# A change to a kernel

A Trainium2 kernel in raw Bass. Each change is traced through the code before it is run; then its result is given, and at the end why.

## The inputs

From the reference program:

~~~python
D_MODEL = 1024
BATCH = 1
SEQ = 256
DEPTH = 1
D_FF = 2816
HEAD_DIM = 64
NSA_HEADS = 8
NSA_KV_GROUPS = 2
NSA_HPG = NSA_HEADS // NSA_KV_GROUPS
CMP_BLOCK = 32
CMP_STRIDE = 16
CMP_HIDDEN = 256
SEL_BLOCK = 64
SEL_TOP_N = 16
SEL_Q_BLOCK = 64
WINDOW = 512
WIN_Q_BLOCK = 128
FOX_HEADS = 8
FOX_Q_BLOCK = 128
MEM_LEN = 256
MEM_HEADS = 4
MEM_HEAD_DIM = D_MODEL // MEM_HEADS
NUM_BUCKETS = 32
MAX_DISTANCE = 128
RMS_EPS = 1e-6
NEG_INF = -1e30
FORCE_BONUS = 1e4
NSA_Q = NSA_HEADS * HEAD_DIM
NSA_KV = NSA_KV_GROUPS * HEAD_DIM
FOX_W = FOX_HEADS * HEAD_DIM
IN_SPLITS = (NSA_Q, NSA_KV, NSA_KV, NSA_KV, NSA_KV, NSA_KV, NSA_KV, 3 * NSA_HEADS,
             FOX_W, FOX_W, FOX_W, FOX_HEADS, D_MODEL, D_MODEL)
IN_WIDTH = NSA_Q + 6 * NSA_KV + 3 * NSA_HEADS + 3 * FOX_W + FOX_HEADS + 2 * D_MODEL
DEPTH_2 = 2
N_A_LAYERS = DEPTH_2 // 2
N_B_LAYERS = DEPTH_2 - N_A_LAYERS
RWKV_HEADS = D_MODEL // HEAD_DIM
GN_EPS = 64e-5
N_Q_HEADS = D_MODEL // HEAD_DIM
N_KV_HEADS = 2
def setup_inputs(seed=0):
    out = dict(first_inputs(seed))
    for name, value in second_inputs(seed + 1).items():
        if name != "x":
            out[name + "_2"] = value
    return out
def setup_inputs(seed=0):
    import zlib
    import numpy as np
    out = dict(_drawn_inputs(seed))
    spreads = {}
    factors = {'ffn1_norm': 4.266,
     'mix_norm': 4.044,
     'cmp_pos_k': 4.257,
     'mem_q_norm': 8.0,
     'mem_kv_norm': 8.0,
     'ffn2_norm': 5.422,
     'ln_mix_2': 2.677,
     'a_w1_2': 8.0,
     'a_w2_2': 8.0,
     'a_gn_g_2': 5.337,
     'a_gn_b_2': 4.672,
     'kv_norm_2': 8.0,
     'k_gain_2': 8.0,
     'b_q_gain_2': 8.0,
     'b_sinks_2': 45.44}
    for name, (base, spread) in spreads.items():
        noise = np.random.default_rng([zlib.crc32(name.encode()), seed]).standard_normal(out[name].shape)
        drawn = base * np.exp(spread * noise) if base else spread * noise
        out[name] = __import__('jax').numpy.asarray(drawn.astype(out[name].dtype))
    for name, factor in factors.items():
        out[name] = (out[name] * factor).astype(out[name].dtype)
    return out
~~~

## The kernel

This version passes the check below. Parts that the changes do not touch are left out, as marked.

~~~python
from contextlib import ExitStack
import numpy as np
import concourse.bass as bass
from concourse import mybir
P = 128
SEQ = 256
TT = SEQ // P
D = 1024
KC = D // P
HD = 64
D_FF = 2816
D_FF2 = 4 * D
HEADS = 8
# ... lines 14 to 16 left out
NCMP = SEQ // CMP_STRIDE - 1
# ... lines 18 to 23 left out
RMS_EPS = 1e-6
# ... lines 25 to 27 left out
RING = 4
# ... lines 29 to 43 left out
FIRST = {}
# ... lines 45 to 48 left out
TILES = _at
# ... lines 50 to 65 left out
    out, at = {}, 0
    for name, width in table:
# ... lines 68 to 73 left out
class Signal:
    def __init__(self, handle):
        self.handle, self.total, self.base = handle, 0, 0
    def one(self, n=1):
        self.total += n
        return self.handle, n
    def at(self, k):
        assert self.base + k > 0
        return self.handle, self.base + k
class Parts:
    pass
class Unit:
    def __init__(self, keys, scores, combine, values, store, sink=None, gate=None):
        self.keys, self.scores, self.combine, self.values, self.store = keys, scores, combine, values, store
        self.sink, self.gate = sink, gate
class Chain:
    def __init__(self, eng, signal):
        self.eng, self.steps = eng, signal
    def done(self, ins):
        ins.then_inc(*self.steps.one())
        self.eng.wait_ge(self.steps.handle, self.steps.total)
def build(nc, a, out, stop=None):
    ctx = ExitStack()
    with ctx:
# ... lines 98 to 100 left out
        def sig(name):
            if name not in signals:
                signals[name] = Signal(ctx.enter_context(nc.semaphore(name)))
            return signals[name]
        def sb(stack, name, shape, dtype=F32):
            return stack.enter_context(nc.sbuf_tensor(name, shape, dtype))
# ... lines 107 to 111 left out
        e.sig, e.sb, e.stage, e.pair = sig, sb, stage, pair
# ... lines 113 to 116 left out
        e.const = sb(ctx, "const_sb", [P, CONST_N])
        e.small = sb(ctx, "small_sb", [P, SMALL_N])
        e.stat = sb(ctx, "stat", [P, 8])
        e.ps = ctx.enter_context(nc.psum_tensor("ps", [P, 8, 512], F32))
        e.loaded = [Signal(ctx.enter_context(nc.semaphore(f"tile_loaded{i}"))) for i in range(RING)]
# ... lines 122 to 133 left out
            mixer_section(e, stop)
            first.close()
        stages = [
            ("load", lambda: load_stage(e)),
# ... lines 138 to 155 stand in the diff
def const(e, name):
    lo, hi = CONST_AT[name]
    return e.const[:, lo:hi]
def place_in_cut(g):
    return g - sum(r < g for r in RAW)
def feed(e, sp, upto):
    last = min(TILES, upto + RING)
    while e.issued < last:
# ... lines 164 to 171 left out
def multiplied(e, eng, g, half=1):
# ... lines 173 to 176 left out
    tile, before = CUT[n // 2], n - SPLIT
# ... lines 178 to 183 left out
def heads_after(e, act, done):
    while may_split(e.hi_issued, done):
        n = e.hi_issued
        tile, before = CUT[n // 2], n - SPLIT
# ... lines 188 to 191 left out
        act.activation(e.w_hi[:, n % SPLIT, :], e.ring[:, tile % RING, span(n % 2, HALF)],
                       ACT.Copy).then_inc(e.tile_hi.handle, 1)
        e.hi_issued += 1
def rests_after(e, dve, done):
    while may_split(e.lo_issued, done):
        n = e.lo_issued
        dve.wait_ge(e.tile_hi.handle, n + 1)
        dve.tensor_tensor(e.w_lo[:, n % SPLIT, :], e.ring[:, CUT[n // 2] % RING, span(n % 2, HALF)],
                          e.w_hi[:, n % SPLIT, :].bitcast(F32), ALU.subtract).then_inc(e.tile_lo.handle, 1)
# ... lines 201 to 225 left out
def span(n, width):
    return slice(n * width, (n + 1) * width)
# ... lines 228 to 243 left out
def row_to_natural(e, pe, g, src, k0, bank0, first, last):
    for k in range(2):
        w = arrived(e, pe, g, k)
        for t in range(TT):
            for half in range(2):
                mm = product(pe, e.ps[:, bank0 + 2 * t + half, :], cut(src, ALL, k0 + k, span(t, P)),
                             cut(w, ALL, span(half, 512)), first and k == 0, last and k == 1)
        mm.then_inc(*e.tile_done.one())
def add_residual(e, dve, bank0, scale):
    for t in range(TT):
# ... lines 254 to 263 stand in the diff
        t, half = n // 2, n % 2
        return ALL, slice(4 * half, 4 * half + 4), span(t, P)
    if act is not None:
        for n in range(4):
            act.wait_ge(*scaled.at(n + 1))
            act.activation(dst[0][place(n)], tmp[:, n], ACT.Copy).then_inc(*headed.one())
        return
    for n in range(5):
        if n < 4:
            dve.wait_ge(*turned.at(n + 1))
            dve.tensor_tensor(tmp[:, n], e.ps[:, n, :].rearrange("p (k n) -> p k n", k=4), factor(n % 2, n // 2),
                              ALU.mult).then_inc(*scaled.one())
# ... lines 276 to 335 stand in the diff
    nc = e.nc
    steps = width // 256
    per = 3 if gated else 2
    g0 = FIRST[section]
    depth = 3
    act_done, whole_ready, hi_ready, hidden_ready = (
        e.sig(x) for x in ("gate_ready", "hidden_whole_ready", "hidden_hi_ready", "hidden_ready"))
    def up_tile(j, which):
        return g0 + (per - 1) * j + max(j - LAG, 0) + which
    def down_tile(j):
        return g0 + (per - 1) * min(j + LAG + 1, steps) + j
    with nc.Block() as block, ExitStack() as stack:
        hid = e.pair(stack, "hidden", [P, depth * 2, SEQ])
        whole = e.sb(stack, f"hidden_whole{nc.next_id()}", [P, 2, 2 * SEQ])
        tmp = e.sb(stack, f"gate{nc.next_id()}", [P, 2, 2 * SEQ])
# ... lines 351 to 354 left out
        def _(sp):
            feed(e, sp, g0 + per * steps)
# ... lines 357 to 371 left out
        def _(act):
            for j in range(steps):
# ... lines 374 to 376 left out
                act.activation(tmp[:, j % 2, :], e.ps[:, 2 * (j % 2), :],
                               ACT.Silu if gated else ACT.Relu).then_inc(*act_done.one())
                heads_before(e, act, up_tile(j, per - 2) + 1)
                act.wait_ge(*whole_ready.at(j + 1))
                act.activation(slot(hid[0], j), whole[:, j % 2, :], ACT.Copy).then_inc(*hi_ready.one())
# ... lines 382 to 386 left out
        def _(dve):
            for j in range(steps):
# ... lines 389 to 395 left out
                dve.tensor_tensor(whole[:, j % 2, :], e.ps[:, 2 * (j % 2) + 1, :] if gated else tmp[:, j % 2, :],
                                  tmp[:, j % 2, :], ALU.mult).then_inc(*whole_ready.one())
                dve.wait_ge(*hi_ready.at(j + 1))
                dve.tensor_tensor(slot(hid[1], j), whole[:, j % 2, :], slot(hid[0], j).bitcast(F32),
                                  ALU.subtract).then_inc(*hidden_ready.one())
                if j + 1 < steps:
# ... lines 402 to 408 stand in the diff
    by = {"scalar": e.sig("act_evacuated"), "vector": e.sig("dve_evacuated")}
    counts, order = {"scalar": 0, "vector": 0}, []
    for job in jobs:
        counts[job[3]] += 1
        order.append(counts[job[3]])
    def evacuate_all(eng, kind):
        for n, (g, _, _, who, evacuate) in enumerate(jobs):
# ... lines 416 to 419 left out
    with nc.Block() as block:
        @block.sync
        def _(sp):
            feed(e, sp, jobs[-1][0] + 1)
        @block.tensor
        def _(pe):
            for n, (g, product, src, _, _) in enumerate(jobs):
                if n >= 8:
                    pe.wait_ge(*by[jobs[n - 8][3]].at(order[n - 8]))
                product(e, pe, g, src, n % 8)
        @block.scalar
        def _(act):
            evacuate_all(act, "scalar")
        @block.vector
        def _(dve):
            evacuate_all(dve, "vector")
def out_stage(e, section, src):
    e.stage()
    g0 = FIRST[section]
    with e.nc.Block() as block:
        @block.sync
        def _(sp):
            feed(e, sp, g0 + 4)
# ... lines 443 to 449 stand in the diff
                heads_before(e, act, g0 + i + 1)
        @block.vector
# ... lines 452 to 458 stand in the diff
    loaded, shared, stored, table_done, cmp_done, copied = (
        e.sig(x) for x in ("load0", "shared_loaded", "load1", "bias_row_ready", "cmp_bias_ready", "bias_row_copied"))
    with nc.Block() as block, ExitStack() as stack:
        buckets = e.sb(stack, "bucket_sb", [BUCKETS + 1, 1024])
# ... lines 463 to 465 left out
        def _(sp):
            a = e.a
            sp.dma_start(buckets[:, :], e.a.buckets).then_inc(*loaded.one(16))
            sp.dma_start(table[:, :], e.a.table).then_inc(*loaded.one(16))
            sp.dma_start(e.flip[:, :], e.a.flip).then_inc(*loaded.one(16))
            sp.dma_start(e.x[:, :, :], a.x.rearrange("(t p) d -> p t d", p=P)).then_inc(*shared.one(16))
            sp.dma_start(e.const[:, 0:CONST_WIDE], a.const[:, 0:CONST_WIDE]).then_inc(*shared.one(16))
            sp.dma_start(e.const[0:RH, CONST_WIDE:], a.const[0:RH, CONST_WIDE:]).then_inc(*shared.one(16))
            sp.dma_start(e.small[:, :], a.small).then_inc(*shared.one(16))
            feed(e, sp, 0)
            sp.wait_ge(*shared.at(64))
        @block.scalar
        def _(act):
            act.wait_ge(*copied.at(1))
            act.dma_start(e.f_dram, row[:, :]).then_inc(*stored.one(16))
            act.wait_ge(*stored.at(16))
            act.dma_start(e.bias[:, :, :], bass.AP(e.f_dram.tensor, 0, [[1, P], [512, HEADS], [1, SEQ]])).then_inc(*e.bias_back.one(16))
        @block.tensor
        def _(pe):
            pe.wait_ge(*loaded.at(48))
            pe.matmul(e.ps[0:HEADS, 0, :], table[:, :], buckets[:, 512:1024], start=True,
                      stop=True).then_inc(*table_done.one())
            for t in range(TT):
                for c in range(NCMP):
                    at = t * P - CMP_STRIDE * c - (CMP_BLOCK - 1) + 255
                    n = (t * NCMP + c) * HEADS
                    mm = pe.matmul(e.ps[:, 1, n:n + HEADS], buckets[:, at:at + P], table[:, :], start=True, stop=True)
            mm.then_inc(*cmp_done.one())
        @block.vector
        def _(dve):
            dve.wait_ge(*table_done.at(1))
            dve.tensor_copy(row[:, :], e.ps[0:HEADS, 0, :]).then_inc(*copied.one())
            dve.wait_ge(*cmp_done.at(1))
# ... lines 499 to 515 stand in the diff
        row = e.sb(stack, "final_row", [P, D])
        scratch = e.sb(stack, "final_squares", [P, TT, D])
        @block.sync
        def _(sp):
# ... lines 520 to 525 stand in the diff
            act.wait_ge(*mean.at(1))
            act.activation(e.stat[:, 4:6], e.stat[:, 2:4], ACT.Sqrt).then_inc(*root.one())
# ... lines 528 to 533 stand in the diff
            dve.wait_ge(*root.at(1))
            link.done(dve.reciprocal(e.stat[:, 6:8], e.stat[:, 4:6]))
            dve.wait_ge(*row_loaded.at(16))
            for t in range(TT):
                dve.scalar_tensor_tensor(out=e.x[:, t, :], in0=e.x[:, t, :], scalar=e.stat[:, 6 + t:7 + t],
                                         in1=row[:, :], op0=ALU.mult, op1=ALU.mult)
# ... lines 540 to 542 left out
def attention_stage(e, units, fillers=(), hT=None, wide=False):
# ... lines 544 to 552 left out
    with nc.Block() as block, ExitStack() as stack:
# ... lines 554 to 556 left out
        stat = e.sb(stack, f"lane_stats{tag}", [P, 2, 6, 4])
# ... lines 558 to 563 left out
            def _(sp):
                feed(e, sp, last_tile + 1)
        @block.tensor
        def _(pe):
            for step in range(n + 3):
# ... lines 569 to 579 left out
                if 0 <= u < n:
# ... lines 581 to 584 left out
                    for lane in range(4):
                        for kb in range(blocks):
                            at = (lane * blocks + kb) * P
                            tr = pe.transpose(e.ps[:, 4 + at // 512, at % 512:at % 512 + P],
                                              s[:, u % DEPTH, lane, kb * P:(kb + 1) * P], const(e, "ident"))
                    tr.then_inc(*turned.one())
# ... lines 591 to 601 left out
        def _(act):
            for step in range(n + 2):
# ... lines 604 to 612 left out
                if step < len(fillers):
                    g, dst = fillers[step]
                    tile_after(e, act, g)
                    act.activation(dst, e.ps[:, 7, :], ACT.Copy).then_inc(*filled.one())
                u = step - 2
                if u >= 0:
                    act.wait_ge(*turned.at(u + 1))
                    if u >= 2:
                        act.wait_ge(*values_ready.at(2 * (u - 1)))
                    width = 4 * units[u].keys
                    src = e.ps[:, 4:6, :].rearrange("p b n -> p (b n)")[:, 0:width]
                    act.activation(pT[:, u % 2, 0:width], src, ACT.Copy).then_inc(*copied.one())
        @block.vector
        def _(dve):
            link = Chain(dve, dve_chain)
            for step in range(n + 3):
                if step < n:
                    dve.wait_ge(*scores_ready.at(step + 1))
                    if step >= DEPTH:
                        dve.wait_ge(*turned.at(step - DEPTH + 1))
# ... lines 633 to 641 left out
                    else:
# ... lines 643 to 646 left out
                        dve.tensor_tensor(two(st[:, 4, :]), sink, two(st[:, 0, :]),
                                          ALU.add).then_inc(*max_ready.one())
# ... lines 649 to 668 left out
                if 0 <= u < n:
                    dve.wait_ge(*values_ready.at(2 * (u + 1)))
                    units[u].store(link, out_ap(u)).then_inc(*stored.one())
def mixer_section(e, stop):
    nc = e.nc
# ... lines 674 to 680 stand in the diff
        m.vsw = e.sb(stack, "v_sel_win", [P, TT, 2 * P])
        m.qf = e.sb(stack, "q_fox", [P, 4, SEQ])
        m.kf = e.sb(stack, "k_fox", [P, 4, SEQ])
        m.vf = e.sb(stack, "v_fox", [P, TT, 512])
# ... lines 685 to 706 left out
def mixer_projections(e, m):
    g = FIRST["mix"]
    flat = lambda v: v.rearrange("p m n -> p (m n)")
    def to_pairs(act, bank):
        for kind in range(2):
            for group in range(GROUPS):
                src = bank[group * HD:(group + 1) * HD, kind * SEQ:(kind + 1) * SEQ]
                act.activation(m.pairs_kv[kind][0:HD, group, :], src, ACT.Copy)
                last = act.activation(m.pairs_kv[kind][HD:P, group, 0:SEQ - 1], src[:, 1:SEQ], ACT.Copy)
        return last
    def copy_to(dst, scale=1.0):
# ... lines 718 to 734 left out
def misc_stage(e, m):
    e.stage()
    nc = e.nc
    gates_done, natural_ready, logits_done, z_ready, exp_done, ln_ready, ln_done, chain, act_chain = (
        e.sig(x) for x in ("gate_logits_ready", "logits_copied", "forget_logits_ready", "forget_z_ready", "forget_exp_done",
                           "forget_ln_in", "forget_ln_done", "dve_step", "act_step"))
# ... lines 741 to 743 left out
    with nc.Block() as block, ExitStack() as stack:
        @block.sync
        def _(sp):
            feed(e, sp, FIRST["gate_first"] + 1)
        natural = e.sb(stack, "forget_natural", [P, TT, HEADS])
        @block.tensor
        def _(pe):
# ... lines 751 to 758 left out
            for t in range(TT):
                tr = pe.transpose(e.ps[0:HEADS, 0, span(t, P)], natural[:, t, :], const(e, "ident"))
# ... lines 761 to 802 left out
def compress_stage(e, m):
    e.stage()
    nc = e.nc
    g0 = FIRST["cmp"]
    NB = GROUPS * NCMP
    (filled, hidden_turned, hidden_copied, blocks_ready, gelu_done, kc_done, vc_done, kc_copied, scores_done, sub_ready, exp_done, weights_ready,
     turned, chain) = (e.sig(x) for x in (
         "filler_copied", "cmp_hidden_turned", "cmp_hidden_copied", "blocks_ready", "cmp_gelu_done", "cmp_k_ready", "cmp_v_ready", "cmp_k_copied", "scores_ready",
         "max_ready", "sums_ready", "weights_ready", "weights_turned", "dve_step"))
    with nc.Block() as block, ExitStack() as stack:
# ... lines 813 to 819 left out
        def _(sp):
            feed(e, sp, g0 + 4 + FILLERS)
        @block.tensor
        def _(pe):
# ... lines 824 to 836 left out
            for kind in range(2):
                pe.wait_ge(*gelu_done.at(kind + 1))
                for mt in range(2):
                    tr = pe.transpose(e.ps[:, 2, (2 * kind + mt) * 32:(2 * kind + mt) * 32 + NB],
# ... lines 841 to 861 left out
            for t in range(TT):
                for h in range(HEADS):
                    tr = pe.transpose(e.ps[0:NCMP, h // 2, (h % 2) * SEQ + t * P:(h % 2) * SEQ + (t + 1) * P],
# ... lines 865 to 867 left out
        def _(act):
            for kind in range(2):
                tile_after(e, act, g0 + 2 * kind + 1)
                act.activation(natural[:, kind, :], e.ps[0:NB, kind, 0:256], ACT.Gelu_apprx_tanh).then_inc(*gelu_done.one())
            for n in range(FILLERS):
                tile_after(e, act, g0 + 4 + n)
                act.activation(m.ab[:, 2 * n + 2:2 * n + 4, :].rearrange("p m n -> p (m n)"), e.ps[:, 7, :],
                               ACT.Copy).then_inc(*filled.one())
            act.wait_ge(*sub_ready.at(1))
            act.activation(pc[:, :, :, :].rearrange("p t h c -> p (t h c)"),
                           pc[:, :, :, :].rearrange("p t h c -> p (t h c)"), ACT.Exp).then_inc(*exp_done.one())
            heads_after(e, act, 2 * (g0 + 4 + FILLERS))
        @block.vector
        def _(dve):
            link = Chain(dve, chain)
            for kind in range(2):
                pos = small(e, "pos_k" if kind == 0 else "pos_v")
                for half in range(2):
                    src = m.pairs_kv[kind][:, :, 16 * half:16 * half + 240].rearrange("p g (c s) -> p s g c", s=16)[:, 0:16:2]
# ... lines 887 to 988 left out
def up_stage(e, m):
    e.stage()
    nc = e.nc
    g0 = FIRST["up"]
    sig_done, y_done, headed, chain = (e.sig(x) for x in ("sigmoid_done", "y_done", "x_hi_ready", "dve_step"))
    flat = lambda v: v.rearrange("p m n -> p (m n)")
    with nc.Block() as block, ExitStack() as stack:
# ... lines 996 to 998 left out
        def _(sp):
            feed(e, sp, g0 + 4)
        @block.scalar
        def _(act):
            heads_before(e, act, g0 + 1)
            for n in range(4):
                for half in range(2):
                    v = flat(m.ab[:, 8 * half + 2 * n:8 * half + 2 * n + 2, :])
                    act.activation(v, v, ACT.Sigmoid).then_inc(*sig_done.one())
            for n in range(4):
                heads_before(e, act, g0 + n + 1)
                act.wait_ge(*y_done.at(n + 1))
                act.activation(flat(m.hT[0][:, 2 * n:2 * n + 2, :]), y[:, n % 2, :], ACT.Copy).then_inc(*headed.one())
        @block.tensor
        def _(pe):
            for n in range(4):
                if n >= 2:
                    pe.wait_ge(*y_done.at(n - 1))
                for mt in range(2):
                    w = chunks_of(arrived(e, pe, g0 + n, mt))
                    for which, src in enumerate((m.o_nsa, m.o_fox)):
                        for k in range(4):
                            mm = product(pe, e.ps[:, 2 * (n % 2) + which, span(mt, SEQ)],
                                         cut(w, ALL, 4 * which + k, ALL), cut(src, ALL, k, ALL), k == 0, k == 3)
                    mm.then_inc(*e.tile_done.one())
        @block.vector
        def _(dve):
            link = Chain(dve, chain)
            def rest(n):
                dve.wait_ge(*headed.at(n + 1))
                dve.tensor_tensor(flat(m.hT[1][:, 2 * n:2 * n + 2, :]), y[:, n % 2, :],
                                  flat(m.hT[0][:, 2 * n:2 * n + 2, :]).bitcast(F32), ALU.subtract)
            for n in range(4):
# ... lines 1032 to 1038 left out
                dve.tensor_tensor(y[:, n % 2, :], y[:, n % 2, :], part[:, n % 2, :], ALU.add).then_inc(*y_done.one())
            rest(3)
def memory_section(e, stop):
    nc = e.nc
    with ExitStack() as stack:
        km = e.sb(stack, "k_mem", [P, KC, SEQ])
        vm = e.sb(stack, "v_mem", [P, TT, D])
        qm = e.sb(stack, "q_mem", [P, KC, SEQ])
# ... lines 1047 to 1054 stand in the diff
            return lambda dve, bank: dve.tensor_copy(vm[:, :, n * 256:(n + 1) * 256], bank.rearrange("p (t n) -> p t n", t=TT))
        project_stage(e, [(FIRST["memk"] + n, col_to_T, memT, "scalar", to(km, n)) for n in range(4)]
                      + [(FIRST["memv"] + n, col_to_natural, memT, "vector", natural(n)) for n in range(4)]
                      + [(FIRST["memq"] + n, col_to_T, hT, "scalar", to(qm, n)) for n in range(4)])
        attention_stage(e, [memory_unit(e, t, qm, km, vm, om) for t in range(TT)], wide=True)
        out_stage(e, "memo", om)
def load_mem_stage(e, mem):
    e.stage()
    loaded = e.sig("load0")
    with e.nc.Block() as block:
        @block.sync
        def _(sp):
            sp.dma_start(mem[:, :, :], e.a.mem.rearrange("(t p) d -> p t d", p=P)).then_inc(*loaded.one(16))
            sp.wait_ge(*loaded.at(16))
# ... lines 1069 to 1090 left out
def rwkv_section(e, stop):
    with ExitStack() as stack:
# ... lines 1093 to 1095 left out
        w.v = e.sb(stack, "v_rwkv", [P, TT, D])
        w.bonus = e.sb(stack, "bonus", [P, TT, RH])
        with ExitStack() as inner:
            w.h, w.xx = big(inner, "h", "xx")
# ... lines 1100 to 1106 stand in the diff
        w.before, w.bT, w.kmT = big(stack, "before", "bT", "kmT")
        with ExitStack() as inner:
            w.cum, w.ep, w.em = big(inner, "cum", "ep", "em")
            w.AR = e.sb(inner, "AR", [P, PAIRS, NCH, 2, C])
# ... lines 1111 to 1123 left out
def rwkv_projections(e, w):
    e.stage()
    nc = e.nc
    (xx_ready, xs_ready, headed, split, evacuated, lora_in, lora_hidden, lora_out, lora_copied, tail_loaded) = (
        e.sig(x) for x in ("token_shift_ready", "xs_ready", "x_hi_ready", "mixed_ready", "act_evacuated",
                           "lora_in_done", "lora_hidden_ready", "lora_out_done", "lora_out_copied", "load0"))
    mu = small(e, "mu").rearrange("p (n k) -> p n k", n=6)
    xs = [(w.gT, w.aT, w.ldT)[n % 3] for n in range(6)]
# ... lines 1132 to 1134 left out
    with nc.Block() as block:
        @block.sync
        def _(sp):
            sp.dma_start(w.g2_tail[:, :], e.a.g2_tail).then_inc(*tail_loaded.one(16))
            feed(e, sp, g_lora + 2)
        @block.vector
        def _(dve):
# ... lines 1142 to 1147 left out
            def rest(n):
                dve.wait_ge(*headed.at(n + 1))
                dve.tensor_tensor(w.mixed[n % 2][1][:, :, :], xs[n][:, :, :],
                                  w.mixed[n % 2][0][:, :, :].bitcast(F32), ALU.subtract).then_inc(*split.one())
# ... lines 1152 to 1255 left out
     bonus_done, chain) = (e.sig(x) for x in (
         "cum_ready", "cum_prev_ready", "decays_ready", "kk_ready", "kk_squared", "kk_sums_done", "kk_clamped",
         "root_ready", "kk_inverse_ready", "kk_inverse_spread", "rk_ready", "bonus_done", "dve_step"))
    all2 = lambda v: v[:, :, :].rearrange("p m n -> p (m n)")
    over = lambda name: small(e, name).unsqueeze(2).to_broadcast([P, KC, SEQ])
    before, cum, ep, em = w.before, w.cum, w.ep, w.em
# ... lines 1262 to 1306 left out
        def _(act):
            act.wait_ge(*kk_ready.at(1))
            act.activation(sq, w.bT[:, :, :], ACT.Square).then_inc(*squared.one())
            act.wait_ge(*sums_done.at(1))
            act.activation(inv[:, 0, :], e.ps[0:RH, 0, 0:SEQ], ACT.Sqrt).then_inc(*root.one())
            act.wait_ge(*cum_ready.at(1))
            act.activation(all2(ep), all2(cum), ACT.Exp).then_inc(*exps.one())
            act.activation(all2(em), all2(cum), ACT.Exp, scale=-1.0).then_inc(*exps.one())
            act.wait_ge(*prev_ready.at(1))
            act.activation(all2(before), all2(before), ACT.Exp).then_inc(*exps.one())
# ... lines 1317 to 1345 left out
    v.tmp = flat(w.em)
# ... lines 1347 to 1349 left out
def rwkv_grams(e, w):
# ... lines 1351 to 1353 left out
    k_done, b_done, turned, copied = (e.sig(x) for x in ("gram_k_done", "gram_b_done", "bk_turned", "bk_copied"))
    read = e.sig("gram_read")
    stored, loaded, solved, restored = (e.sig(x) for x in ("load1", "load0", "inverse_ready", "load2"))
    mask = const(e, "gram_mask").unsqueeze(1).to_broadcast([P, PAIRS, 2 * C])
    with nc.Block() as block:
        @block.tensor
        def _(pe):
# ... lines 1361 to 1371 left out
            for n in range(8):
                src = (w.bT, w.kmT)[n // 4]
# ... lines 1374 to 1376 left out
                for k in range(4):
                    tr = pe.transpose(e.ps[:, bank, k * P:(k + 1) * P], src[:, 4 * half + k, t * P:(t + 1) * P], const(e, "ident"))
# ... lines 1379 to 1397 left out
        def _(act):
            for n in range(8):
                dst = (v.b_nat, v.k_nat)[n // 4]
                t, half = (n % 4) // 2, n % 2
                act.wait_ge(*turned.at(n + 1))
                act.activation(dst[:, t, half * 512:(half + 1) * 512], e.ps[:, 4 + n if n < 4 else n - 4, :], ACT.Copy)
# ... lines 1404 to 1435 left out
    half = base
    while half < C:
        for at in range(0, C, 2 * half):
# ... lines 1439 to 1450 left out
def rwkv_chunks(e, w):
    e.stage()
    v = rwkv_views(w)
    both = lambda name: (e.sig(name + "_even"), e.sig(name + "_odd"))
    z_ready, z_done, chain, loaded = (e.sig(x) for x in ("state_ready", "state_done", "dve_step", "load0"))
    w_done, w_copied, u_done, u_copied, y_done, y_copied = (
        both(x) for x in ("rhs_done", "rhs_copied", "u_done", "u_copied", "y_done", "y_copied"))
# ... lines 1458 to 1481 left out
        def _(sp):
            for ch in range(NCH):
                q, b = ch % 4, ch // 4
                sp.dma_start(v.invT[q * C:(q + 1) * C, b, :, :], e.t_dram[ch].rearrange("h j i -> j h i")).then_inc(
                    *(inverses if ch else inverse0).one(16))
            lo, hi = ROWS_AT["gn_g"][0], ROWS_AT["gn_b"][1]
            sp.dma_start(w.before[:, :, :].rearrange("p m n -> p (m n)"), e.a.rows[:, lo:hi]).then_inc(*loaded.one(16))
            sp.wait_ge(*inverse0.at(16))
            sp.wait_ge(*inverses.at(16 * (NCH - 1)))
            sp.wait_ge(*loaded.at(16))
# ... lines 1492 to 1543 left out
        def _(act):
            copy = lambda dst, src: act.activation(dst, src, ACT.Copy)
            for ch in range(NCH):
                copy_rhs(act, copy, 0, ch)
                copy_u(act, copy, 0, ch)
                if ch % 4 == 3:
                    copy_y(act, copy, 0, ch)
# ... lines 1551 to 1568 left out
def rwkv_group_norm(e, w, dst):
    e.stage()
    (centred, squared, var_ready, root, y_ready, turned, chain) = (
        e.sig(x) for x in ("y_centred", "squares_summed", "mean_ready", "root_ready", "x_normed", "x_turned", "dve_step"))
# ... lines 1573 to 1576 left out
    gain = flat(w.before)[:, 0:D].unsqueeze(1).to_broadcast([P, TT, D])
    shift = flat(w.before)[:, D:2 * D].unsqueeze(1).to_broadcast([P, TT, D])
    with e.nc.Block() as block, ExitStack() as stack:
        st = e.sb(stack, "gn_stats", [P, 5, NH])
        tmp = e.sb(stack, "y_gated_whole", [P, 4, 4, P])
# ... lines 1582 to 1584 left out
        def _(dve):
# ... lines 1586 to 1589 left out
            dve.tensor_tensor(y, y, over(1), ALU.subtract).then_inc(*centred.one())
            bonus = w.bonus[:, :, :].rearrange("p t h -> p (t h)").unsqueeze(2).to_broadcast([P, NH, HD])
            dve.tensor_tensor(heads(w.kmT), heads_of_v(w), bonus, ALU.mult)
            dve.wait_ge(*squared.at(1))
            link.done(dve.tensor_reduce(st[:, 2, :], heads(w.aT), AX, ALU.add))
            dve.tensor_scalar(st[:, 2, :], st[:, 2, :], 1.0 / HD, GN_EPS, ALU.mult, ALU.add).then_inc(*var_ready.one())
            dve.wait_ge(*root.at(1))
# ... lines 1597 to 1600 left out
            dve.tensor_tensor(flat(w.bT), flat(w.bT), flat(w.kmT), ALU.add).then_inc(*y_ready.one())
            split_scaled(e, None, dve, gate, dst, tmp)
        @block.scalar
        def _(act):
            act.wait_ge(*centred.at(1))
            act.activation(flat(w.aT), flat(w.bT), ACT.Square).then_inc(*squared.one())
            act.wait_ge(*var_ready.at(1))
            act.activation(st[:, 3, :], st[:, 2, :], ACT.Sqrt).then_inc(*root.one())
            split_scaled(e, act, None, gate, dst, tmp)
        @block.tensor
        def _(pe):
            pe.wait_ge(*y_ready.at(1))
            for n in range(4):
                t, half = n // 2, n % 2
                for k in range(4):
                    tr = pe.transpose(e.ps[:, n, k * P:(k + 1) * P],
                                      tokens(w.bT)[:, t, (4 * half + k) * P:(4 * half + k + 1) * P], const(e, "ident"))
                tr.then_inc(*turned.one())
def heads_of_v(w):
    return w.v[:, :, :].rearrange("p t (h d) -> p (t h) d", d=HD)
def swa_section(e, stop):
    nc = e.nc
    with ExitStack() as stack:
        s = Parts()
        s.q = e.sb(stack, "q_swa", [P, PAIRS + 1, SEQ])
# ... lines 1626 to 1633 stand in the diff
def swa_projections(e, s, kvT, hT):
    e.stage()
    g_kv, g_q = FIRST["kv"], FIRST["wq"]
    (raw, squared, sums_done, mean_ready, root, inv_ready, spread, sinks_loaded, chain) = (
        e.sig(x) for x in ("qk_copied", "qk_squared", "qk_sums_done", "mean_ready", "root_ready", "qk_inverse_ready",
                           "qk_inverse_spread", "load0", "dve_step"))
    head_sum = const(e, "head_sum").rearrange("p (m n) -> p m n", m=PAIRS)
    head_back = const(e, "head_back").rearrange("p (m n) -> p m n", m=PAIRS)
    flat = lambda v: v.rearrange("p m n -> p (m n)")
    with e.nc.Block() as block, ExitStack() as stack:
# ... lines 1644 to 1646 left out
        def _(sp):
            sp.dma_start(s.sinks[:, :], e.a.rows[:, slice(*ROWS_AT["sinks"])]).then_inc(*sinks_loaded.one(16))
            feed(e, sp, g_q + 4)
            sp.wait_ge(*sinks_loaded.at(16))
        @block.tensor
        def _(pe):
# ... lines 1653 to 1664 left out
            pe.wait_ge(*squared.at(1))
            pe.matmul(e.ps[0:RH, 7, 0:SEQ], head_sum[:, 0, :], sq[:, PAIRS, :], start=True, stop=True)
            for pair in range(PAIRS):
                if pair % 2 == 0:
                    pe.wait_ge(*squared.at(pair // 2 + 2))
# ... lines 1670 to 1680 left out
        def _(act):
            tile_after(e, act, g_kv)
            act.activation(s.q[:, PAIRS, :], e.ps[:, 0, 0:SEQ], ACT.Copy).then_inc(*raw.one())
            act.activation(sq[:, PAIRS, :], e.ps[:, 0, 0:SEQ], ACT.Square).then_inc(*squared.one())
            act.activation(s.v[:, :, :], e.ps[:, 5, 0:SEQ].rearrange("p (t n) -> p t n", t=TT), ACT.Copy).then_inc(*raw.one())
            for n in range(4):
                tile_after(e, act, g_q + n)
                act.activation(flat(s.q[:, 2 * n:2 * n + 2, :]), e.ps[:, 1 + n, :], ACT.Copy).then_inc(*raw.one())
                act.activation(flat(sq[:, 2 * n:2 * n + 2, :]), e.ps[:, 1 + n, :], ACT.Square).then_inc(*squared.one())
            act.wait_ge(*mean_ready.at(1))
            act.activation(inv[:, 1], inv[:, 0], ACT.Sqrt).then_inc(*root.one())
# ... lines 1692 to 1740 left out
    for at in range(0, len(columns), 256):
        yield w[:, columns[at:at + 256]].reshape(KC, P, 2, P).transpose(1, 2, 0, 3).reshape(P, TILE)
def row_tiles(w):
    for at in range(0, w.shape[0], 256):
# ... lines 1745 to 1752 left out
    half = n_heads // 2
# ... lines 1754 to 1767 left out
    at, start = {}, 0
    for name, width in (("q_n", 512), ("k_c", 128), ("v_c", 128), ("k_s", 128), ("v_s", 128), ("k_w", 128),
                        ("v_w", 128), ("g", 24), ("q_f", 512), ("k_f", 512), ("v_f", 512), ("f", 8),
                        ("ga", D), ("gb", D)):
        at[name] = np.arange(start, start + width)
# ... lines 1773 to 1778 left out
        for half in range(2):
# ... lines 1780 to 1818 left out
    for name, width in SMALL:
# ... lines 1820 to 1827 left out
        for half in range(2):
# ... lines 1829 to 1870 left out
    a.x, a.mem, a.stream, a.small, a.const = (aps[n] for n in ("x", "mem", "stream", "small", "const"))
# ... lines 1872 to 1876 left out
~~~

## The check

Each version is built for the chip and then run in the instruction-level simulator with its race detector on. The run must end, and the outputs must be finite and agree with the reference within bounds. A version can fail by a data race, a semaphore race, a deadlock, NaN or inf, wrong values, a read of memory that it has not written, or a refusal by the build. The simulator fills memory that was never written with NaN and refuses most reads of bytes that still belong to an earlier tile. The race detector takes semaphore waits and drains, with what follows from them, as order. Queue order serves between TensorE's matmuls and transposes, except in the row-tile case below; on another engine it does not order a compute instruction's write after an earlier compute instruction's read, whatever the distance. It also counts as data races, when nothing orders them, two engines on one PSUM bank and 32-partition quadrant, reads included; two matmuls from different row tiles of one tiling mode into one bank and quadrant; and two Pool instructions in which different Q7 cores both read or both write the same 16 partitions, the cores being counted from each operand's start partition. A wait on an engine's compute instruction covers its earlier compute instructions. Most reads of SBUF or PSUM bytes last written under another tensor's name are refused, padding included.

## Change 1, to the kernel above

~~~diff
--- before.py
+++ after.py
@@ -138,18 +138,18 @@
             ("ffn1", lambda: ffn_stage(e, "ffn1", "ffn1_norm", D_FF, True)),
             ("mixer", mixer),
             ("memory", lambda: memory_section(e, stop)),
-            ("ffn2", lambda: ffn_stage(e, "ffn2", "ffn2_norm", D_FF, True)),
+            ("ffn2", lambda: ffn_stage(e, "ffn2", "ffn2_norm", D_FF, True, 1.0)),
             ("final", lambda: final_norm_stage(e)),
             ("rwkv", lambda: rwkv_section(e, stop)),
-            ("mlp1", lambda: ffn_stage(e, "mlp1", "ln_mlp0", D_FF2, False)),
+            ("mlp1", lambda: ffn_stage(e, "mlp1", "ln_mlp0", D_FF2, False, 1.0)),
             ("swa", lambda: swa_section(e, stop)),
-            ("mlp2", lambda: ffn_stage(e, "mlp2", "ln_mlp1", D_FF2, False)),
+            ("mlp2", lambda: ffn_stage(e, "mlp2", "ln_mlp1", D_FF2, False, 1.0)),
         ]
         for name, make in stages:
             make()
             if stop and (stop == name or stop.startswith(name + ".")):
                 break
-        store_stage(e)
+        store_stage(e, 0.5 if stop in ("ffn1", "ffn2") else None if stop in ("final", "load") else 1.0)
 def small(e, name):
     lo, hi = SMALL_AT[name]
     return e.small[:, lo:hi]
@@ -254,10 +254,11 @@
         for half in range(2):
             xs = e.x[:, t, half * 512:(half + 1) * 512]
             if scale == 1.0:
-                dve.tensor_tensor(xs, e.ps[:, bank0 + 2 * t + half, :], xs, ALU.add)
+                last = dve.tensor_tensor(xs, e.ps[:, bank0 + 2 * t + half, :], xs, ALU.add)
             else:
-                dve.scalar_tensor_tensor(out=xs, in0=e.ps[:, bank0 + 2 * t + half, :], scalar=scale, in1=xs,
-                                         op0=ALU.mult, op1=ALU.add)
+                last = dve.scalar_tensor_tensor(out=xs, in0=e.ps[:, bank0 + 2 * t + half, :], scalar=scale, in1=xs,
+                                                op0=ALU.mult, op1=ALU.add)
+    return last
 def split_scaled(e, act, dve, factor, dst, tmp, whole=None):
     turned, scaled, headed = e.sig("x_turned"), e.sig("x_scaled"), e.sig("x_hi_ready")
     def place(n):
@@ -276,60 +277,96 @@
         if n >= 1:
             dve.wait_ge(*headed.at(n))
             dve.tensor_tensor(dst[1][place(n - 1)], tmp[:, n - 1], dst[0][place(n - 1)].bitcast(F32), ALU.subtract)
-def norm_stage(e, gain, src=None, dst=None, plain=False):
+class NormJob:
+    def __init__(self, outs, src=None):
+        self.outs, self.src = outs, src
+def norm_stage(e, jobs, residual=None):
     e.stage()
     nc = e.nc
-    src = e.x if src is None else src
-    squares, mean, root, normed, turned, chain = (
-        e.sig(n) for n in ("squares_summed", "mean_ready", "root_ready", "x_normed", "x_turned", "dve_step"))
-    g = small(e, gain)
-    factor = lambda half, t: g[:, 4 * half:4 * half + 4].unsqueeze(2).to_broadcast([P, 4, P])
+    added, squares, mean, diag_ready, turned, headed, chain = (
+        e.sig(n) for n in ("residual_added", "squares_summed", "mean_ready", "diagonal_ready", "x_turned",
+                           "x_hi_ready", "dve_step"))
+    root = e.sig("root_ready")
+    units = [(j, t) for j in range(len(jobs)) for t in range(TT)]
+    source = lambda j: e.x if jobs[j].src is None else jobs[j].src
     with nc.Block() as block, ExitStack() as stack:
-        xn = e.sb(stack, f"xn{nc.next_id()}", [P, TT, D])
-        tmp = None if plain else e.sb(stack, f"x_scaled{nc.next_id()}", [P, 4, 4, P])
+        squared = e.sb(stack, f"squares{nc.next_id()}", [P, D])
+        diag = e.sb(stack, f"diagonals{nc.next_id()}", [P, len(units), P])
+        stat = e.sb(stack, f"norm_stats{nc.next_id()}", [P, 4, len(units)])
+        def turned_chunk(j, k):
+            return e.ps[:, 4 * j + k // 2, span(k % 2, SEQ)]
         @block.scalar
         def _(act):
-            for t in range(TT):
-                act.activation(xn[:, t, :], src[:, t, :], ACT.Square,
-                               accum_out=e.stat[:, t:t + 1]).then_inc(*squares.one())
-            act.wait_ge(*mean.at(1))
-            act.activation(e.stat[:, 4:6], e.stat[:, 2:4], ACT.Sqrt).then_inc(*root.one())
+            def square(n):
+                j, t = units[n]
+                if residual is not None and j == 0:
+                    act.wait_ge(*added.at(t + 1))
+                if n >= 1:
+                    act.wait_ge(*squares.at(n))
+                act.activation(squared[:, :], source(j)[:, t, :], ACT.Square,
+                               accum_out=stat[:, 0, n:n + 1]).then_inc(*squares.one())
+            for n in range(len(units)):
+                square(n)
+                act.wait_ge(*mean.at(n + 1))
+                act.activation(stat[:, 2, n:n + 1], stat[:, 1, n:n + 1], ACT.Sqrt).then_inc(*root.one())
             heads_after(e, act, e.tile_done.total)
-            if not plain:
-                split_scaled(e, act, None, factor, dst, tmp)
+            for j, job in enumerate(jobs):
+                for b in range(4):
+                    act.wait_ge(*turned.at(4 * j + b + 1))
+                    for gain, dst, plain in job.outs:
+                        for k in (2 * b, 2 * b + 1):
+                            last = act.activation((dst if plain else dst[0])[:, k, :], turned_chunk(j, k), ACT.Copy,
+                                                  scale=small(e, gain)[:, k:k + 1])
+                    last.then_inc(*headed.one())
         @block.vector
         def _(dve):
             link = Chain(dve, chain)
-            dve.wait_ge(*squares.at(TT))
-            dve.tensor_scalar(e.stat[:, 2:4], e.stat[:, 0:2], 1.0 / D, RMS_EPS, ALU.mult,
-                              ALU.add).then_inc(*mean.one())
-            dve.wait_ge(*root.at(1))
-            link.done(dve.reciprocal(e.stat[:, 6:8], e.stat[:, 4:6]))
-            for t in range(TT):
-                dve.tensor_scalar(xn[:, t, :], src[:, t, :], e.stat[:, 6 + t:7 + t], None,
-                                  ALU.mult).then_inc(*normed.one())
-            if plain:
-                for n in range(4):
-                    t, half = n // 2, n % 2
-                    dve.wait_ge(*turned.at(n + 1))
-                    dve.tensor_tensor(dst[:, 4 * half:4 * half + 4, span(t, P)],
-                                      e.ps[:, n, :].rearrange("p (k n) -> p k n", k=4), factor(half, t), ALU.mult)
-            else:
-                split_scaled(e, None, dve, factor, dst, tmp)
+            def add(t):
+                for half in range(2):
+                    xs = e.x[:, t, span(half, 512)]
+                    if residual == 1.0:
+                        x = dve.tensor_tensor(xs, e.ps[:, 4 + 2 * t + half, :], xs, ALU.add)
+                    else:
+                        x = dve.scalar_tensor_tensor(out=xs, in0=e.ps[:, 4 + 2 * t + half, :], scalar=residual, in1=xs,
+                                                     op0=ALU.mult, op1=ALU.add)
+                x.then_inc(*added.one())
+            if residual is not None:
+                add(0)
+                add(1)
+            for n, (j, t) in enumerate(units):
+                dve.wait_ge(*squares.at(n + 1))
+                dve.tensor_scalar(stat[:, 1, n:n + 1], stat[:, 0, n:n + 1], 1.0 / D, RMS_EPS, ALU.mult,
+                                  ALU.add).then_inc(*mean.one())
+                dve.wait_ge(*root.at(n + 1))
+                link.done(dve.reciprocal(stat[:, 3, n:n + 1], stat[:, 2, n:n + 1]))
+                dve.tensor_scalar(diag[:, n, :], const(e, "ident"), stat[:, 3, n:n + 1], None,
+                                  ALU.mult).then_inc(*diag_ready.one())
             rests_after(e, dve, e.tile_done.total)
+            for j, job in enumerate(jobs):
+                for b in range(4):
+                    dve.wait_ge(*headed.at(4 * j + b + 1))
+                    for gain, dst, plain in job.outs:
+                        for k in (2 * b, 2 * b + 1):
+                            if not plain:
+                                dve.scalar_tensor_tensor(out=dst[1][:, k, :], in0=turned_chunk(j, k),
+                                                         scalar=small(e, gain)[:, k:k + 1],
+                                                         in1=dst[0][:, k, :].bitcast(F32), op0=ALU.mult,
+                                                         op1=ALU.subtract)
         @block.tensor
         def _(pe):
-            for n in range(4):
-                t, half = n // 2, n % 2
-                if half == 0:
-                    pe.wait_ge(*normed.at(t + 1))
-                for k in range(4):
-                    tr = pe.transpose(e.ps[:, n, span(k, P)], xn[:, t, span(4 * half + k, P)], const(e, "ident"))
-                tr.then_inc(*turned.one())
-def ffn_stage(e, section, gain, width, gated):
+            for n, (j, t) in enumerate(units):
+                if j == 1 and residual is not None:
+                    pe.wait_ge(*added.at(TT))
+                pe.wait_ge(*diag_ready.at(n + 1))
+                for k in range(KC):
+                    mm = pe.matmul(turned_chunk(j, k)[:, span(t, P)], source(j)[:, t, span(k, P)], diag[:, n, :],
+                                   start=True, stop=True)
+                    if t == TT - 1 and k % 2 == 1:
+                        mm.then_inc(*turned.one())
+def ffn_stage(e, section, gain, width, gated, residual=None):
     with ExitStack() as stack:
         hT = e.pair(stack, "hT", [P, KC, SEQ])
-        norm_stage(e, gain, None, hT)
+        norm_stage(e, [NormJob([(gain, hT, False)])], residual)
         ffn_products(e, section, hT, width, gated)
 def ffn_products(e, section, hT, width, gated):
     e.stage()
@@ -402,7 +439,6 @@
                     rests_before(e, dve, up_tile(j + 1, 0))
             for j in range(steps - LAG, steps):
                 tile_after(e, dve, down_tile(j))
-            add_residual(e, dve, 4, 0.5 if gated else 1.0)
 def project_stage(e, jobs, extra=None):
     e.stage()
     nc = e.nc
@@ -443,7 +479,7 @@
         @block.tensor
         def _(pe):
             for i in range(4):
-                row_to_natural(e, pe, g0 + i, src, 2 * i, 0, i == 0, i == 3)
+                row_to_natural(e, pe, g0 + i, src, 2 * i, 4, i == 0, i == 3)
         @block.scalar
         def _(act):
             for i in range(4):
@@ -452,7 +488,6 @@
         def _(dve):
             for i in range(4):
                 tile_after(e, dve, g0 + i)
-            add_residual(e, dve, 0, 1.0)
 def load_stage(e):
     e.stage()
     nc = e.nc
@@ -499,17 +534,24 @@
             for t in range(TT):
                 n = NCMP * HEADS
                 dve.tensor_copy(e.cmp_bias[:, t], e.ps[:, 1, t * n:(t + 1) * n].rearrange("p (c h) -> p h c", h=HEADS))
-def store_stage(e):
+def store_stage(e, residual):
     e.stage()
-    stored = e.sig("stored")
+    stored, added = e.sig("stored"), e.sig("residual_added")
     with e.nc.Block() as block:
+        @block.vector
+        def _(dve):
+            if residual:
+                add_residual(e, dve, 4, residual).then_inc(*added.one())
         @block.sync
         def _(sp):
+            if residual:
+                sp.wait_ge(*added.at(1))
             sp.dma_start(e.out.rearrange("(t p) d -> p t d", p=P), e.x[:, :, :]).then_inc(*stored.one(16))
             sp.wait_ge(*stored.at(16))
 def final_norm_stage(e):
     e.stage()
     nc = e.nc
+    added = e.sig("residual_added")
     row_loaded, squares, mean, root, chain = (
         e.sig(n) for n in ("load0", "squares_summed", "mean_ready", "root_ready", "dve_step"))
     with nc.Block() as block, ExitStack() as stack:
@@ -520,6 +562,7 @@
             sp.dma_start(row[:, :], e.a.rows[:, slice(*ROWS_AT["final_norm"])]).then_inc(*row_loaded.one(16))
         @block.scalar
         def _(act):
+            act.wait_ge(*added.at(1))
             for t in range(TT):
                 act.activation(scratch[:, t, :], e.x[:, t, :], ACT.Square,
                                accum_out=e.stat[:, t:t + 1]).then_inc(*squares.one())
@@ -528,6 +571,7 @@
         @block.vector
         def _(dve):
             link = Chain(dve, chain)
+            add_residual(e, dve, 4, 0.5).then_inc(*added.one())
             dve.wait_ge(*squares.at(TT))
             dve.tensor_scalar(e.stat[:, 2:4], e.stat[:, 0:2], 1.0 / D, RMS_EPS, ALU.mult,
                               ALU.add).then_inc(*mean.one())
@@ -674,7 +718,7 @@
     with ExitStack() as stack:
         m = Parts()
         m.hT = e.pair(stack, "hT", [P, KC, SEQ])
-        norm_stage(e, "mix_norm", None, m.hT)
+        norm_stage(e, [NormJob([("mix_norm", m.hT, False)])], 0.5)
         m.pairs_kv = [e.sb(stack, f"cmp_in{n}", [P, GROUPS, SEQ]) for n in range(2)]
         m.q = e.sb(stack, "q_nsa", [P, 4, SEQ])
         m.ksw = e.sb(stack, "k_sel_win", [P, 2, SEQ])
@@ -1047,8 +1091,7 @@
         om, memT, hT = (e.pair(stack, name, [P, KC, SEQ]) for name in ("o_mem", "memT", "hT"))
         mem = e.sb(stack, "mem_sb", [P, TT, D])
         load_mem_stage(e, mem)
-        norm_stage(e, "mem_kv_norm", mem, memT)
-        norm_stage(e, "mem_q_norm", None, hT)
+        norm_stage(e, [NormJob([("mem_q_norm", hT, False)]), NormJob([("mem_kv_norm", memT, False)], mem)], 1.0)
         def to(dst, n):
             return lambda act, bank: act.activation(dst[:, 2 * n:2 * n + 2, :].rearrange("p m n -> p (m n)"), bank, ACT.Copy)
         def natural(n):
@@ -1100,7 +1143,7 @@
             w.mixed = [e.pair(inner, f"mixed{n}", [P, KC, SEQ]) for n in range(2)]
             w.hid = e.sb(inner, "lora_hidden", [P, 3, SEQ])
             w.g2_tail = e.sb(inner, "g2_tail_sb", [32, D])
-            norm_stage(e, "ln_mix0", None, w.h, plain=True)
+            norm_stage(e, [NormJob([("ln_mix0", w.h, True)])])
             rwkv_projections(e, w)
         if stop == "rwkv.proj":
             return
@@ -1626,8 +1669,7 @@
         s.v = e.sb(stack, "v_swa", [P, TT, P])
         s.sinks = e.sb(stack, "sinks_sb", [P, RH])
         s.o, kvT, hT = (e.pair(stack, name, [P, KC, SEQ]) for name in ("o_swa", "kvT", "hT"))
-        norm_stage(e, "kv_norm", None, kvT)
-        norm_stage(e, "ln_mix1", None, hT)
+        norm_stage(e, [NormJob([("kv_norm", kvT, False), ("ln_mix1", hT, False)])], 1.0)
         swa_projections(e, s, kvT, hT)
         attention_stage(e, [swa_unit(e, s, t, j) for t in range(TT) for j in range(4)])
         out_stage(e, "wo2", s.o)
~~~

### Trace

1. The hunks in order.
   - Stage table: ffn2, mlp1 and mlp2 get residual 1.0; `store_stage` gets a residual factor.
   - `add_residual` returns its last instruction.
   - `norm_stage` is rewritten: jobs, diagonal matmuls into banks 4j..4j+3, new `squares`, `diagonals` and `norm_stats`, semaphores `residual_added` and `diagonal_ready`.
   - `ffn_stage` passes the residual; `ffn_products` and `out_stage` lose their adds, and `out_stage` moves to banks 4-7.
   - `store_stage` and `final_norm_stage` add first, counting `residual_added`.
   - Mixer, memory, rwkv and swa use the new calls; memory and swa merge two norms into one.

2. Residual bookkeeping: is every product added once, at the right factor? ffn1 leaves its sum in banks 4-7 (the removed call used 4). The mixer norm adds it with 0.5. Memory adds 1.0, ffn2 1.0 after `out_stage(e, "memo", om)`, final 0.5 after gated ffn2. rwkv adds none, since final already added. mlp1 adds 1.0 for rwkv, swa 1.0 for mlp1, mlp2 1.0 for swa, store 1.0 for mlp2. The ends of the mixer and rwkv sections are left out. The printed `out_stage` is the shared output stage, and nothing printed contradicts its use there.

3. Do banks 4-7 survive until the add? Between mixer and memory stands `load_mem_stage`, which is one DMA into `mem`; no PSUM is touched. Between the other pairs the next stage is the adding one. `row_to_natural` with bank0 = 4 writes 4 + 2t + half, so 4..7, the banks that `add_residual(e, dve, 4, ...)` and `add` read: `e.ps[:, 4 + 2 * t + half, :]`. The products' stages still have DVE run `tile_after` for the last tiles before their block ends.

4. Does e.x get read before it is added? In the norm, `add(0)` counts `residual_added` to base+1 and `add(1)` to base+2. ACT's square of unit t waits `added.at(t + 1)` for j == 0. The increment is on the second half's instruction; a wait on it covers the first half. For memory, job 0 has src None, so it is e.x, and job 1 is `mem`, which needs no such wait because `load_mem_stage` waits 16. PE reads e.x after `diag_ready.at(n + 1)`, which DVE raises after both adds. DVE's own adds touch disjoint slices. Closed.

5. The statistics chain, unit 0: ACT writes stat[:,0,0], squares = 1; DVE waits 1, writes stat[:,1,0], mean = 1; ACT waits, writes stat[:,2,0], root = 1; DVE waits, reciprocal into stat[:,3,0], and `link.done` waits for it. Then `diag[:, 0, :]` reads that scalar. The Trainium skill's VectorE page warns that a pointer scalar written just before is read stale without a semaphore; `self.eng.wait_ge(self.steps.handle, self.steps.total)` supplies it. Unit 1 repeats with counts 2; in memory the last is unit 3 with counts 4. ACT overwrites `squared` only after `act.wait_ge(*squares.at(n))`. No cycle: ACT's square n+1 needs nothing from DVE beyond the adds.

6. The matmul: out[d, tok'] = sum over tok of source[tok, d] * diag[tok, tok'] = x[tok', d] * rstd[tok']. The ident times the per-partition reciprocal is diagonal, so this is the normalised transpose. Target for j=0, k=0, t=0: bank 0, columns 0-127; k=1, t=1: bank 0, columns 384-511; k=7, t=1: bank 3. For j=1: banks 4-7, within eight banks. Each matmul is `start=True, stop=True`. Could a later start destroy the t=0 half? By the Trainium skill's PSUM page a first matmul clears only the bits of the bank, never data, and nothing here accumulates, so the halves stay. e.x is F32, and the kernel already runs plain F32 matmuls on the loaded buckets.

7. The `turned` count: the increment falls at t = 1 and odd k, so k = 1, 3, 5, 7 gives 1..4 for job 0 and 5..8 for job 1. ACT waits 4j + b + 1 and reads banks 4j + b. At count b+1 all four matmuls into that bank (k = 2b, 2b+1, t = 0, 1) are earlier or equal in PE order, and PE does not return to it. DVE reads the bank after `headed.at(4 * j + b + 1)`, raised on ACT's last activation of all outputs; ACT is then at bank b+1. No two engines share a bank at once. In memory PE writes 4-7 for job 1 while ACT and DVE read 0-3; the residual reads of 4-7 precede through both `added.at(TT)` and diag_ready.

8. swa: outs are kvT and hT, both from one normalised e.x with different gains; earlier two norms ran over the same x. Each bank makes four activations, then one headed. DVE runs four subtracts. rwkv: plain, dst is w.h itself, DVE only waits.

9. Operand legality. ACT Copy takes `scale=small(e, gain)[:, k:k + 1]`, an SBUF [P,1] pointer; the ScalarE page states that scale may be a per-partition pointer, so Copy yields gain times input. DVE's subtraction has one PSUM tensor, one SBUF tensor and one scalar: (psum * gain) - hi, all starting at partition 0. The low half is therefore the rest of the same product. Whether the builder restricts a pointer scale on Copy is not visible in the lines.

10. Weight splitting: `heads_after(e, act, e.tile_done.total)` stays after ACT's statistics and before its copies; `rests_after` stays after DVE's diagonals. DVE waits `tile_hi` counts that ACT issues without waiting on DVE's later work. No loop forms.

11. final: ACT waits `added.at(1)`, raised on the last add. DVE's later rescale of e.x follows `squares.at(TT)`, hence ACT's reads and its own adds. store: SP waits `added.at(1)` before the DMA. Signal bases are taken after `e.stage()`, whose body is left out; the new names use the same form.

12. Space shrinks: xn (8 KiB) and x_scaled (8 KiB) go; squares is 4 KiB, diagonals at most 2 KiB. Every byte of `squared`, `diag` and `stat` that is read is written first in its block.

13. Nothing found fails. The riskiest access is the overwrite of banks 4-7 by memory's second job while they hold the residual; `pe.wait_ge(*added.at(TT))` closes it. What remains is the pointer scale on Copy and the unseen ends of two sections. The forecast is a pass.

Verdict before the run: it passes the check (chance of passing: 85 in 100).

### Result

The version passed the check.

## Why change 1 passed

A near version failed with a data race:

~~~text
PsumBankConflict: PSUM bank conflict (core 0): Activation READ(ps) and the earlier PE WRITE(ps) both use PSUM bank 0, partitions 0-31, and nothing orders them: the earlier instruction is PE instruction #33 and engine Activation is only synchronized with PE instructions through #32.
Prior Instruction I-239 :  PE Matmult out=[dt.float32@ps_set+256:[[4096, 128], [1, 128]]] in=[dt.float32@diagonals132_set:[[256, 128], [1, 128]], dt.float32@x_sb_set+128:[[2048, 128], [1, 128]]] start_tensor_calc=True stop_tensor_calc=True tile_size=(128, 128) tile_position=(0, 0)  update:S[x_turned]++1
[cut]
~~~

From that version to this one (the hunks that bear on the fault; one other is left out):

~~~diff
--- before.py
+++ after.py
@@ -294,7 +294,6 @@
         diag = e.sb(stack, f"diagonals{nc.next_id()}", [P, len(units), P])
         stat = e.sb(stack, f"norm_stats{nc.next_id()}", [P, 4, len(units)])
-        def turned_chunk(j, t, k):
-            at = (k % 2) * SEQ + t * P
-            return e.ps[:, 4 * j + k // 2, at:at + P]
+        def turned_chunk(j, k):
+            return e.ps[:, 4 * j + k // 2, span(k % 2, SEQ)]
         @block.scalar
         def _(act):
@@ -312,11 +311,12 @@
                 act.activation(stat[:, 2, n:n + 1], stat[:, 1, n:n + 1], ACT.Sqrt).then_inc(*root.one())
             heads_after(e, act, e.tile_done.total)
-            for n, (j, t) in enumerate(units):
-                for gain, dst, plain in jobs[j].outs:
-                    for k in range(KC):
-                        act.wait_ge(*turned.at(KC * n + k + 1))
-                        to = dst if plain else dst[0]
-                        act.activation(to[:, k, span(t, P)], turned_chunk(j, t, k), ACT.Copy,
-                                       scale=small(e, gain)[:, k:k + 1]).then_inc(*headed.one())
+            for j, job in enumerate(jobs):
+                for b in range(4):
+                    act.wait_ge(*turned.at(4 * j + b + 1))
+                    for gain, dst, plain in job.outs:
+                        for k in (2 * b, 2 * b + 1):
+                            last = act.activation((dst if plain else dst[0])[:, k, :], turned_chunk(j, k), ACT.Copy,
+                                                  scale=small(e, gain)[:, k:k + 1])
+                    last.then_inc(*headed.one())
         @block.vector
         def _(dve):
@@ -361,6 +360,8 @@
                 pe.wait_ge(*diag_ready.at(n + 1))
                 for k in range(KC):
-                    pe.matmul(turned_chunk(j, t, k), source(j)[:, t, span(k, P)], diag[:, n, :], start=True,
-                              stop=True).then_inc(*turned.one())
+                    mm = pe.matmul(turned_chunk(j, k)[:, span(t, P)], source(j)[:, t, span(k, P)], diag[:, n, :],
+                                   start=True, stop=True)
+                    if t == TT - 1 and k % 2 == 1:
+                        mm.then_inc(*turned.one())
 def ffn_stage(e, section, gain, width, gated, residual=None):
     with ExitStack() as stack:
~~~

The riskiest place is the handoff of PSUM banks 0-3 from TensorE to ScalarE. One bank now holds two chunks, k = 2b and 2b + 1, each with two token halves, so four matmuls write it.

The line that keeps it right is `if t == TT - 1 and k % 2 == 1:` before `mm.then_inc(*turned.one())`. With `act.wait_ge(*turned.at(4 * j + b + 1))`, ScalarE reads a bank only after its last matmul, and TensorE does not return to it in this stage.

The near version counted `turned` on every matmul and let ScalarE start at `turned.at(KC * n + k + 1)`. At count 1, chunk 0 is done, but chunk 1 goes into the same bank at offset 256. The message shows that: the unordered write is `ps_set+256`, PE instruction #33, with Activation synchronized only through #32. The Activation read is likely the copy of chunk 0; its instruction is cut.

The columns are disjoint, but the rule, given in the check's text and on the Trainium skill's PSUM page, goes by bank and 32-partition quadrant.

Memory's second job reuses banks 4-7, which hold the residual; `pe.wait_ge(*added.at(TT))` puts it after the adds.

On a chip. No chip run of this version is shown, and a pass in the simulator leaves that open.

The trace in hindsight. The forecast was right. Step 7 decided it: it counted four matmuls per bank and tied `turned` to the last one, exactly what the near version lacked.

Step 5 has one false sentence: "ACT's square n+1 needs nothing from DVE beyond the adds". ScalarE runs `act.wait_ge(*mean.at(n + 1))` and the square root before `square(n + 1)`, so it needs DVE's mean of unit n. No cycle follows, since DVE waits for that mean only on the squares of unit n, and its earlier waits are on earlier units.

Step 13 ranks the reuse of banks 4-7 as riskiest, while the near version failed at bank 0.

The pass settles, for build and simulator, the pointer scale on Copy left open in step 9. Step 2 rested on left-out section ends, step 11 on the unseen body of `e.stage()`.

To carry over. When a change packs several matmul outputs into one PSUM bank and quadrant and another engine drains it, check that the semaphore is raised on the last write there or on a later matmul, not on the chunk being read, unless TensorE waits for that reader before it writes there again.
